# Fast-unit weight sums T1 and T3 of both FFN up-projections moved from GpSimd to the Vector engine

A Trainium2 kernel in raw Bass, reviewed for correctness before it was run.

## The reference

~~~python
import math
import jax, jax.numpy as jnp
from jax import lax
import numpy as np
D_MODEL = 1024
BATCH = 1
SEQ = 512
DEPTH = 1
CHUNK = 64
Q_BLOCK = 128
D_FF = 2816
EPS = 1e-6
GLA_HEADS = 4
GLA_DK = 48
GLA_DV = 96
GLA_RANK = 16
GLA_GATE_NORM = 16.0
DIFF_HEADS = 4
DIFF_DQK = 48
DIFF_DV = 96
CONV_DIM = 256
CONV_WIDTH = 3
NUM_BUCKETS = 32
MAX_DISTANCE = 128
GLA_WIDTH = GLA_HEADS * GLA_DV
DIFF_WIDTH = DIFF_HEADS * DIFF_DV
MIX_WIDTH = GLA_WIDTH + DIFF_WIDTH + CONV_DIM
IN_SPLITS = (GLA_HEADS * GLA_DK, GLA_HEADS * GLA_DK, GLA_WIDTH, GLA_RANK, GLA_WIDTH,
             DIFF_HEADS * 2 * DIFF_DQK, DIFF_HEADS * 2 * DIFF_DQK, DIFF_WIDTH,
             CONV_DIM, CONV_DIM, CONV_DIM)
N_IN = 3088
kernel_name = "hybrid_gla_diffattn_shortconv_macaron"
def rms_norm(x, g):
    xf = x.astype(jnp.float32)
    y = xf * lax.rsqrt(jnp.mean(xf * xf, axis=-1, keepdims=True) + EPS)
    return (y * g.astype(jnp.float32)).astype(x.dtype)
def swiglu(h, w_gate, w_up, w_down):
    return (jax.nn.silu(h @ w_gate) * (h @ w_up)) @ w_down
def t5_bucket(rel):
    nb = NUM_BUCKETS // 2
    max_exact = nb // 2
    ret = (rel > 0).astype(jnp.int32) * nb
    n = jnp.abs(rel)
    nf = jnp.maximum(n, 1).astype(jnp.float32)
    large = max_exact + (jnp.log(nf / max_exact) / math.log(MAX_DISTANCE / max_exact)
                         * (nb - max_exact)).astype(jnp.int32)
    large = jnp.minimum(large, nb - 1)
    return ret + jnp.where(n < max_exact, n, large)
def gla_chunked(q, k, v, g):
    Bsz, S, H, dk = q.shape
    dv = v.shape[-1]
    nc = S // CHUNK
    def to_chunks(t):
        return t.astype(jnp.float32).reshape(Bsz, nc, CHUNK, H, t.shape[-1]).transpose(1, 0, 3, 2, 4)
    qc = to_chunks(q) * (dk ** -0.5)
    kc, vc = to_chunks(k), to_chunks(v)
    bc = jnp.cumsum(to_chunks(g), axis=3)
    causal = jnp.tril(jnp.ones((CHUNK, CHUNK), bool))[:, :, None]
    def step(state, inp):
        qi, ki, vi, bi = inp
        diff = bi[:, :, :, None, :] - bi[:, :, None, :, :]
        decay = jnp.where(causal, jnp.exp(jnp.where(causal, diff, 0.0)), 0.0)
        scores = jnp.einsum('bhtk,bhtsk,bhsk->bhts', qi, decay, ki)
        b_last = bi[:, :, -1:, :]
        o = scores @ vi + jnp.einsum('bhtk,bhkv->bhtv', qi * jnp.exp(bi), state)
        state = (state * jnp.exp(b_last)[:, :, 0, :, None]
                 + jnp.einsum('bhsk,bhsv->bhkv', ki * jnp.exp(b_last - bi), vi))
        return state, o
    state0 = jnp.zeros((Bsz, H, dk, dv), jnp.float32)
    _, o = lax.scan(step, state0, (qc, kc, vc, bc))
    return o.transpose(1, 0, 3, 2, 4).reshape(Bsz, S, H, dv)
def diff_attention(q1, q2, k1, k2, v, lam, rel_bias):
    Bsz, H, S, d = q1.shape
    nq = S // Q_BLOCK
    scale = d ** -0.5
    kpos = jnp.arange(S)
    bias_table = rel_bias.astype(jnp.float32)
    def to_blocks(t):
        return t.reshape(Bsz, H, nq, Q_BLOCK, d).transpose(2, 0, 1, 3, 4)
    def one_block(args):
        i, q1b, q2b = args
        qpos = i * Q_BLOCK + jnp.arange(Q_BLOCK)
        bias = bias_table[t5_bucket(kpos[None, :] - qpos[:, None])].transpose(2, 0, 1)
        allowed = (kpos[None, :] // CHUNK) <= (qpos[:, None] // CHUNK)
        def attn_map(qb, kk):
            s = jnp.einsum('bhqd,bhkd->bhqk', qb, kk) * scale + bias
            return jax.nn.softmax(jnp.where(allowed, s, -jnp.inf), axis=-1)
        p = attn_map(q1b, k1) - lam * attn_map(q2b, k2)
        return jnp.einsum('bhqk,bhkv->bhqv', p, v)
    o = lax.map(one_block, (jnp.arange(nq), to_blocks(q1), to_blocks(q2)))
    return o.transpose(1, 2, 0, 3, 4).reshape(Bsz, H, S, v.shape[-1])
def short_conv(b_gate, c_gate, u, w):
    z = (c_gate * u).astype(jnp.float32)
    y = lax.conv_general_dilated(z, w.astype(jnp.float32)[:, None, :], window_strides=(1,),
                                 padding=[(CONV_WIDTH - 1, 0)],
                                 dimension_numbers=('NWC', 'WIO', 'NWC'),
                                 feature_group_count=CONV_DIM)
    return b_gate.astype(jnp.float32) * y
def hybrid_mixer(h, w_in, gk_up, gk_bias, gla_norm, lq1, lk1, lq2, lk2, diff_subln,
                 rel_bias, conv_w, w_out, lam_init):
    Bsz, S, _ = h.shape
    offsets = [int(o) for o in np.cumsum(IN_SPLITS)[:-1]]
    p = h @ w_in
    (gq, gk, gv, g_lr, g_gate, dq, dk, dv, cb, cc, ch) = jnp.split(p, offsets, axis=-1)
    g = jax.nn.log_sigmoid((g_lr @ gk_up + gk_bias).astype(jnp.float32)) / GLA_GATE_NORM
    o = gla_chunked(gq.reshape(Bsz, S, GLA_HEADS, GLA_DK), gk.reshape(Bsz, S, GLA_HEADS, GLA_DK),
                    gv.reshape(Bsz, S, GLA_HEADS, GLA_DV), g.reshape(Bsz, S, GLA_HEADS, GLA_DK))
    gla_out = (rms_norm(o, gla_norm)
               * jax.nn.silu(g_gate.astype(jnp.float32).reshape(Bsz, S, GLA_HEADS, GLA_DV))
               ).reshape(Bsz, S, GLA_WIDTH)
    def heads(t, d):
        return t.astype(jnp.float32).reshape(Bsz, S, DIFF_HEADS, d).transpose(0, 2, 1, 3)
    q = heads(dq, 2 * DIFF_DQK)
    k = heads(dk, 2 * DIFF_DQK)
    v = heads(dv, DIFF_DV)
    f32 = jnp.float32
    lam = (jnp.exp(jnp.sum(lq1.astype(f32) * lk1.astype(f32)))
           - jnp.exp(jnp.sum(lq2.astype(f32) * lk2.astype(f32))) + lam_init)
    o = diff_attention(q[..., :DIFF_DQK], q[..., DIFF_DQK:], k[..., :DIFF_DQK], k[..., DIFF_DQK:],
                       v, lam, rel_bias)
    diff_out = (rms_norm(o, diff_subln) * (1.0 - lam_init)).transpose(0, 2, 1, 3).reshape(Bsz, S, DIFF_WIDTH)
    conv_out = short_conv(cb, cc, ch, conv_w)
    mixed = jnp.concatenate([gla_out, diff_out, conv_out], axis=-1).astype(h.dtype)
    return mixed @ w_out
def setup_inputs(seed: int = 0) -> dict:
    key = jax.random.key(seed)
    ks = jax.random.split(key, 32)
    f32 = jnp.float32
    def nrm(i, shape, scale):
        return jax.random.normal(ks[i], shape, f32) * scale
    def gain(i, shape):
        return 1.0 + 0.02 * jax.random.normal(ks[i], shape, f32)
    L = DEPTH
    return {
        "x": nrm(0, (BATCH, SEQ, D_MODEL), 1.0),
        "ffn1_norm": gain(1, (L, D_MODEL)),
        "ffn1_gate": nrm(2, (L, D_MODEL, D_FF), D_MODEL ** -0.5),
        "ffn1_up": nrm(3, (L, D_MODEL, D_FF), D_MODEL ** -0.5),
        "ffn1_down": nrm(4, (L, D_FF, D_MODEL), D_FF ** -0.5),
        "mix_norm": gain(5, (L, D_MODEL)),
        "w_in": nrm(6, (L, D_MODEL, N_IN), D_MODEL ** -0.5),
        "gla_gk_up": nrm(7, (L, GLA_RANK, GLA_HEADS * GLA_DK), GLA_RANK ** -0.5),
        "gla_gk_bias": nrm(8, (L, GLA_HEADS * GLA_DK), 0.1),
        "gla_norm": gain(9, (L, GLA_DV)),
        "diff_lambda_q1": nrm(10, (L, DIFF_DQK), 0.1),
        "diff_lambda_k1": nrm(11, (L, DIFF_DQK), 0.1),
        "diff_lambda_q2": nrm(12, (L, DIFF_DQK), 0.1),
        "diff_lambda_k2": nrm(13, (L, DIFF_DQK), 0.1),
        "diff_subln": gain(14, (L, DIFF_DV)),
        "rel_bias": nrm(15, (NUM_BUCKETS, DIFF_HEADS), 0.5),
        "conv_w": nrm(16, (L, CONV_WIDTH, CONV_DIM), CONV_WIDTH ** -0.5),
        "w_out": nrm(17, (L, MIX_WIDTH, D_MODEL), MIX_WIDTH ** -0.5),
        "ffn2_norm": gain(18, (L, D_MODEL)),
        "ffn2_gate": nrm(19, (L, D_MODEL, D_FF), D_MODEL ** -0.5),
        "ffn2_up": nrm(20, (L, D_MODEL, D_FF), D_MODEL ** -0.5),
        "ffn2_down": nrm(21, (L, D_FF, D_MODEL), D_FF ** -0.5),
        "final_norm": gain(22, (D_MODEL,)),
    }
def reference(x, ffn1_norm, ffn1_gate, ffn1_up, ffn1_down, mix_norm, w_in, gla_gk_up,
              gla_gk_bias, gla_norm, diff_lambda_q1, diff_lambda_k1, diff_lambda_q2,
              diff_lambda_k2, diff_subln, rel_bias, conv_w, w_out, ffn2_norm, ffn2_gate,
              ffn2_up, ffn2_down, final_norm):
    for l in range(DEPTH):
        lam_init = 0.8 - 0.6 * math.exp(-0.3 * l)
        x = x + 0.5 * swiglu(rms_norm(x, ffn1_norm[l]), ffn1_gate[l], ffn1_up[l], ffn1_down[l])
        x = x + hybrid_mixer(rms_norm(x, mix_norm[l]), w_in[l], gla_gk_up[l], gla_gk_bias[l],
                             gla_norm[l], diff_lambda_q1[l], diff_lambda_k1[l], diff_lambda_q2[l],
                             diff_lambda_k2[l], diff_subln[l], rel_bias, conv_w[l], w_out[l],
                             lam_init).astype(x.dtype)
        x = x + 0.5 * swiglu(rms_norm(x, ffn2_norm[l]), ffn2_gate[l], ffn2_up[l], ffn2_down[l])
    return rms_norm(x, final_norm)
_drawn_inputs = setup_inputs
def setup_inputs(seed=0):
    import zlib
    import numpy as np
    out = dict(_drawn_inputs(seed))
    spreads = {}
    factors = {'ffn1_norm': 4.591,
     'gla_gk_bias': 4.232,
     'gla_norm': 8.0,
     'diff_subln': 7.666,
     'ffn2_norm': 8.0,
     'final_norm': 2.822}
    for name, (base, spread) in spreads.items():
        noise = np.random.default_rng([zlib.crc32(name.encode()), seed]).standard_normal(out[name].shape)
        drawn = base * np.exp(spread * noise) if base else spread * noise
        out[name] = __import__('jax').numpy.asarray(drawn.astype(out[name].dtype))
    for name, factor in factors.items():
        out[name] = (out[name] * factor).astype(out[name].dtype)
    return out
~~~

## The kernel before

This version passed the check below.

Parts that the change does not touch are left out, as marked.

~~~python
import math
from contextlib import ExitStack
import numpy as np
import concourse.bass as bass
from concourse import mybir
F32 = mybir.dt.float32
F32R = mybir.dt.float32r
U32 = mybir.dt.uint32
ACT = mybir.ActivationFunctionType
ALU = mybir.AluOpType
AX_X = mybir.AxisListType.X
P = 128
D = 1024
S = 512
FF = 2816
KT = D // P
FT = FF // P
NB = S // P
EPS = 1e-6
LAM_INIT = 0.8 - 0.6 * math.exp(0.0)
DK, DV, RANK = 48, 96, 16
HEADS = 4
COPIES = P // HEADS
CHUNK = 64
NCHUNK = S // CHUNK
GW = HEADS * DV
NEG = -1e30
UPW = KT * P
NATW = 3 * GW
SLOTW = max(UPW, NATW)
WARM_UP = 24
HALF = S // 2
HK = KT // 2
HW = HK * P
PLAIN = 4
FAST = FT - PLAIN
T1, T2, T3, T4, U2 = range(5)
GA, GB, GC = slice(T1, T3), slice(T3, T4), slice(T4, U2 + 1)
S1, S2, S3, S4 = range(4)
PAIR_SLABS = 6
DOWN_SLABS = PAIR_SLABS * KT // 2
DOWN_BANKS = [(6, 2), (4, 5)]
PIECES = 4
PIECEW = UPW // PIECES
NAT_DV, NAT_GV, NAT_GATE = range(3)
NAT_PARTS = [(0, 3), (3, 3), (6, 2)]
T_DQK, T_GQ, T_GK, T_CONV = 0, 8, 10, 12
N_T = 18
MIX = ([("N", NAT_DV, k, n) for k, n in NAT_PARTS] + [("T", t) for t in range(T_CONV)]
       + [("N", NAT_GV, k, n) for k, n in NAT_PARTS] + [("N", NAT_GATE, k, n) for k, n in NAT_PARTS]
       + [("T", t) for t in range(T_CONV, N_T)])
NMIX = len(MIX)
UP1 = 0
DN1 = UP1 + 2 * PLAIN + FAST
MX = DN1 + DOWN_SLABS
WO = MX + NMIX
UP2 = WO + KT
DN2 = UP2 + 2 * PLAIN + FAST
END = DN2 + DOWN_SLABS
def hook(j, half):
    return 2 * j + half
H_ATT = hook(5, 0)
UNITS = HEADS * NB
H_Z = hook(13, 0)
H_X = [hook(14, 1), hook(18, 0)]
H_L = [hook(17, 0), hook(20, 1)]
H_ONORM = hook(15, 0)
H_OTR = hook(16, 1)
H_U = hook(22, 0)
H_O = hook(24, 0)
H_GTR = hook(25, 1)
LEVELS = [32, 16, 8, 4, 2, 1]
L_DIAG, L_CUM, L_SUF = 6, 6, 7
L_ORDER = [L_DIAG] + list(range(6))
L_SPLIT = 4
FINAL_ON_DVE = [True, False, True, False, True, False, True, True]
HALF_BANK = [0, 1]
LAST_STAT = [7, 6]
LAST_MEAN, LAST_SPREAD = 4, 12
# ... lines 80 to 98 left out
def build_layer(nc, xT, up_w, down_w, t_w, nat_w, out_w, gains, gk_up, gk_bias, gla_gain, diff_gain,
                lam_qk, rel_bias, conv_w, onehot, decay_mats, level_masks, ident_c, out):
    tvec = nc.dram_tensor("bias_by_distance", (HEADS * COPIES, 5 * P), F32, kind="Internal")
    with ExitStack() as ctx:
        def sb(name, shape, dt=F32, stack=ctx):
            return stack.enter_context(nc.sbuf_tensor(name, shape, dt))
        def sem(name):
            return ctx.enter_context(nc.semaphore(name))
# ... lines 107 to 141 left out
        small = sb("small", [P, 160])
        with ExitStack() as st:
            dbias = sb("dbias", [P, HEADS, S], stack=st)
            dqk = sb("dqk", [P, 2, 2, S], stack=st)
# ... lines 146 to 156 left out
        x = sb("x", [P, KT, S])
        raw = sb("raw", [P, 2, SLOTW])
        rinv = sb("rinv", [P, S])
        sq_sum = sb("sq_sum", [P, S])
# ... lines 161 to 185 left out
        ps = ctx.enter_context(nc.psum_tensor("ps", [P, 8, S], F32))
        ps8 = ps[:, 4:6, :].rearrange("p a (m t) -> p (a m) t", t=P)
        STAT = 7
# ... lines 189 to 193 left out
        A_BANK, B_BANK, C_BANK = (0, 1), (2, 3), (4, 5)
        first_slabs = [(first_raw[:], first_hi[:], first_lo[:]), (raw[:, 1, :], w_hi[:, 1, :], w_lo[:, 1, :])]
        x_loaded = [sem(f"x_loaded{k}") for k in range(KT)]
        start_loaded = sem("start_loaded")
        mix_loaded, masks_loaded = sem("mix_loaded"), sem("masks_loaded")
        bias_stored = sem("bias_stored")
        bias_loaded = sem("bias_loaded")
        raw_loaded = [sem("raw_loaded0"), sem("raw_loaded1")]
        piece_loaded = [sem(f"piece_loaded{q}") for q in range(PIECES)]
        piece_hi, piece_lo = sem("piece_hi"), sem("piece_lo")
# ... lines 204 to 217 left out
        snap_ready = [sem(f"snap{i}_ready") for i in range(3)]
        u_loaded = [sem("u_loaded0"), sem("u_loaded1")]
        ga_hi, gb_hi, gc_hi = sem("ga_hi"), sem("gb_hi"), sem("gc_hi")
        ga_lo, gb_lo, gc_lo = sem("ga_lo"), sem("gb_lo"), sem("gc_lo")
        t1_ready, t2_ready, t3_ready, t4_ready = (sem(f"t{i}_ready") for i in (1, 2, 3, 4))
        c11_added, c11_scaled, c21_scaled = sem("c11_added"), sem("c11_scaled"), sem("c21_scaled")
        c12_done, c22_done = sem("c12_done"), sem("c22_done")
# ... lines 225 to 244 left out
        def level_bank(n):
            return 6 - 2 * (n % 7 // 2 % 2), n % 7 % 2 * NB * CHUNK
        def slot(s):
            return s % 2
        def loads(s):
            return 16 * (s // 2)
        @block.sync
        def _(sp):
            def load(s, src, n=0):
                if not (isinstance(n, int) and s + n < 3):
                    sp.wait_ge(lo_ready, n + (s - 1))
                w = slab_width(s)
                sp.dma_start(raw[:, slot(s), 0:w], src[:, 0:w]).then_inc(raw_loaded[slot(s)], 16)
            def load_unit(f, up0, b, i):
                v = 2 * i + b
                s = up0 + 2 * PLAIN + b
                load(s, up_w[f, v + PLAIN, 0], 2 * i)
                if isinstance(i, int) and i == 0:
                    sp.wait_ge(slab_used, up0 + 2)
                else:
                    sp.wait_ge(gc_lo, v + (FAST * f - 1))
                sp.dma_start(raw_u[:, b, :], up_w[f, v + PLAIN, 1]).then_inc(u_loaded[b], 16)
            def load_ffn(f, up0, dn0):
                for m in range(2 if up0 == 0 else 0, PLAIN):
                    for half in range(2):
                        load(up0 + 2 * m + half, up_w[f, m, half])
                for b in range(2):
                    load_unit(f, up0, b, 0)
                with sp.Fori(1, FAST // 2) as i:
                    for b in range(2):
                        load_unit(f, up0, b, i)
                for d in range(DOWN_SLABS):
                    if d < 2:
# ... lines 278 to 285 left out
            load(3, up_w[0, 1, 1])
            load_ffn(0, UP1, DN1)
            for j, kind in enumerate(MIX):
                if kind[0] == "T":
# ... lines 290 to 292 left out
                if j == 1:
                    sp.wait_ge(bias_stored, 16)
            with sp.Fori(0, KT // 2) as i:
                for half in range(2):
                    load(WO + half, out_w[2 * i + half], 2 * i)
            load_ffn(1, UP2, DN2)
            for c in range(2):
                for k in range(0, KT, 2):
                    on_dve, all_dve = sum(FINAL_ON_DVE[:k + 2]), sum(FINAL_ON_DVE)
                    sp.wait_ge(final_ready, c * all_dve + on_dve)
                    sp.wait_ge(pool_final, min(c * (KT - all_dve) + k + 2 - on_dve, 2 * (KT - all_dve)))
                    sp.dma_start(out[k:k + 2, :, half_tokens(c)].rearrange("k p s -> p k s"),
                                 x[:, k:k + 2, half_tokens(c)]).then_inc(out_stored, 16)
            sp.wait_ge(out_stored, 16 * KT)
        @block.gpsimd
        def _(pool):
            def square_tile(phase, k):
                n = KT * phase
                if isinstance(k, int) and k == 0:
                    pool.wait_ge(stat_ready, 2 * phase)
                    pool.tensor_tensor(sq_sum[:], x[:, 0, :], x[:, 0, :], ALU.mult).then_inc(sq_added, 1)
                    return
                pool.wait_ge(sq_added, n + k)
                tile_sq = lz[:, 0, :] if phase == 2 else sq[:]
                pool.tensor_tensor(tile_sq, x[:, k, :], x[:, k, :], ALU.mult).then_inc(squared, 1)
                pool.wait_ge(squared, (n - phase - (KT - 1)) + k)
                pool.tensor_tensor(sq_sum[:], sq_sum[:], tile_sq, ALU.add).then_inc(sq_added, 1)
            def square_phase(phase):
                pool.wait_ge(x_updated, KT * (phase - 1) + 1)
                square_tile(phase, 0)
                with pool.Fori(1, KT) as k:
                    pool.wait_ge(x_updated, k + (KT * (phase - 1) + 1))
                    square_tile(phase, k)
            pool.memset(ones[:], 1.0 / D).then_inc(consts_set, 1)
            pool.memset(eps_t[:], EPS).then_inc(consts_set, 1)
            pool.memset(one_t[:], 1.0).then_inc(consts_set, 1)
            def sums(f, up0, b, i):
                v = 2 * i + b
                s = up0 + 2 * PLAIN + b
                pool.wait_ge(raw_loaded[slot(s)], 16 * i + loads(s))
                pool.wait_ge(u_loaded[b], 16 * i + 16 * (FAST // 2 * f + 1))
                if not (isinstance(i, int) and v + f == 0):
                    pool.wait_ge(ga_lo, v + FAST * f)
                pool.tensor_tensor(t_raw[:, T1, :], raw[:, slot(s), 0:HW], raw_u[:, b, 0:HW], ALU.add)\
                    .then_inc(t1_ready, 1)
                if not (isinstance(i, int) and v + f == 0):
                    pool.wait_ge(gb_lo, v + FAST * f)
                pool.tensor_tensor(t_raw[:, T3, :], raw_u[:, b, 0:HW], raw_u[:, b, HW:UPW], ALU.add)\
                    .then_inc(t3_ready, 1)
            def unit_sums(f, up0):
                for b in range(2):
                    sums(f, up0, b, 0)
                with pool.Fori(1, FAST // 2) as i:
                    for b in range(2):
                        sums(f, up0, b, i)
            unit_sums(0, UP1)
            pool.wait_ge(start_dve, 2)
            pool.dma_start(tvec.ap(), tv_s).then_inc(bias_stored, 16)
            square_phase(1)
            pool.wait_ge(bias_stored, 16)
            pool.wait_ge(slab_used, MX)
            pool.wait_ge(x_updated, KT)
            for h in range(HEADS):
                for g in range(HEADS):
                    rows = bass.AP(tvec, h * COPIES * 5 * P + P - 1 - g * COPIES, [[5 * P - 1, COPIES], [1, S]])
                    pool.dma_start(dbias[g * COPIES:(g + 1) * COPIES, h, :], rows).then_inc(bias_loaded, 16)
            for dst, src in ((dmat_in, decay_mats), (bias_row, gk_bias), (gkup, gk_up)):
                pool.dma_start(dst, src).then_inc(mix_loaded, 16)
            pool.wait_ge(pv_done, UNITS)
            pool.dma_start(masks[:], level_masks).then_inc(masks_loaded, 16)
            for p in range(2):
                pool.wait_ge(decay_ready, NB * (p + 1))
                pool.wait_ge(tile_copied, T_GK + 2)
                for lv, hs in enumerate(LEVELS):
                    e, g = (a.rearrange("p (n two h) -> p n two h", two=2, h=hs)[:, :, 1, :]
                            for a in (e_dec[:, lv, :], gqk[:, p, :]))
                    pool.tensor_tensor(e, e, g, ALU.mult).then_inc(products_q_ready, 1)
            square_phase(2)
            unit_sums(1, UP2)
            for c in range(2):
                t = half_tokens(c)
                pool.wait_ge(rinv_ready, 4 + c)
                pool.wait_ge(xgain_ready, KT - 1)
                for k in range(KT):
                    if not FINAL_ON_DVE[k]:
                        pool.tensor_tensor(x[:, k, t], x[:, k, t], rinv[:, t], ALU.mult).then_inc(pool_final, 1)
        @block.tensor
        def _(pe):
            def wait_slab(s, n=0):
                pe.wait_ge(lo_ready, n + (s + 1))
            def three(out_ap, a, b, first, last, resumed=False):
                pe.matmul(out_ap, a[0], b[0], start=first, stop=False, skip_group_check=resumed)
                pe.matmul(out_ap, a[0], b[1], start=False, stop=False, skip_group_check=resumed)
                return pe.matmul(out_ap, a[1], b[0], start=False, stop=last, skip_group_check=resumed)
            def part(s, lo, hi):
                return w_hi[:, slot(s), lo:hi], w_lo[:, slot(s), lo:hi]
            def start_lambda():
                pe.wait_ge(rinv_ready, 1)
                pe.wait_ge(start_dve, 1)
                pe.matmul(ps[:, 7, 0:2], ones[0:DK, :], lamprod[:], start=True, stop=True).then_inc(start_mm, 1)
            def start_bias():
                pe.wait_ge(start_loaded, 16 * 7)
                pe.wait_ge(start_act, 1)
                for lo, hi in ((0, S), (S, 5 * P)):
                    last = pe.matmul(ps[:, 6 + lo // S, 0:hi - lo], relb[:], onehot_s[:, lo:hi],
                                     start=True, stop=True)
                last.then_inc(bias_mm, 1)
            def mean_squares(phase):
                pe.wait_ge(sq_added, KT * (phase + 1))
                for b in range(NB):
                    last = pe.matmul(ps[:, STAT, b:b + 1], sq_sum[:, b * P:(b + 1) * P], ones[:, 0:1],
                                     start=True, stop=True)
# ... lines 405 to 426 left out
            def product(s, bank, first_use, n=0, spread_at=None):
                wait_slab(s, n)
                for k in range(KT):
                    if k == spread_at:
                        spread_rms(0)
                    if first_use is not None:
                        pe.wait_ge(xg_lo_ready, first_use + k + 1)
                    last = three(ps[:, bank, :], part(s, k * P, (k + 1) * P), (xg_hi[:, k, :], xg_lo[:, k, :]),
                                 k == 0, k == KT - 1)
                return last
            def ffn_up(f, up0):
                phase = 2 * f
                def pair(m):
                    b = m % 2
                    first = m == 0
                    if m + f >= 2:
                        pe.wait_ge(gate_scaled, PLAIN * f + m - 1)
                        pe.wait_ge(h_ready, FT * f + m - 1)
                    g = up0 + 2 * m
                    last = product(g, b, KT * phase if first else None)
                    last.then_inc(slab_used, 1)
# ... lines 448 to 454 left out
                def blocks(bank, moving, hi, lo, first):
                    for j in range(HK):
                        c = slice(j * P, (j + 1) * P)
                        end = three(ps[:, bank, 0:HALF], (hi[:, c], lo[:, c]), moving[j],
                                    first and j == 0, j == HK - 1, not first)
                    return end
                def x_block(k0, t):
# ... lines 462 to 464 left out
                def m1_m2(i, b):
                    v = 2 * i + b
                    s = up0 + 2 * PLAIN + b
                    g_hi, g_lo = w_hi[:, slot(s), :], w_lo[:, slot(s), :]
                    if isinstance(i, int) and i == 0:
                        pe.wait_ge(gate_scaled, PLAIN * f + PLAIN - 1 + b)
                    else:
                        pe.wait_ge(c21_scaled, v + (FAST * f - 1))
                    wait_slab(s, 2 * i)
                    blocks(A_BANK[b], x_block(0, 0), g_hi[:, 0:HW], g_lo[:, 0:HW], True).then_inc(m1_done, 1)
                    if not (isinstance(i, int) and i == 0):
                        pe.wait_ge(c11_added, v + (FAST * f - 1))
                    blocks(C_BANK[b], x_block(HK, 0), g_hi[:, HW:UPW], g_lo[:, HW:UPW], True)\
                        .then_inc(slab_used, 1)
                def m4_m3(i, b):
# ... lines 480 to 487 left out
                def m6_m5_m7(i, b):
                    v = 2 * i + b
                    if isinstance(i, int) and v == 0:
                        pe.wait_ge(s_lo_ready, HK * (f + 1))
                    pe.wait_ge(ga_lo, v + (FAST * f + 1))
                    pe.wait_ge(snap_ready[0], v + (FAST * f + 1))
                    blocks(A_BANK[b], s_block(S2), sum_hi[:, T2, :], sum_lo[:, T2, :], False)\
                        .then_inc(m6_done, 1)
                    if isinstance(i, int) and i == 0:
                        pe.wait_ge(h_ready, FT * f + PLAIN - 1 + b)
                    else:
                        pe.wait_ge(c12_done, v + (FAST * f - 1))
                    blocks(B_BANK[b], s_block(S1), sum_hi[:, T1, :], sum_lo[:, T1, :], True)\
                        .then_inc(m5_done, 1)
                    pe.wait_ge(gb_lo, v + (FAST * f + 1))
                    pe.wait_ge(snap_ready[1], v + (FAST * f + 1))
                    blocks(A_BANK[b], s_block(S3), sum_hi[:, T3, :], sum_lo[:, T3, :], False)\
                        .then_inc(m7_done, 1)
                if f == 0:
                    first_pair()
                else:
                    pair(0)
                for m in range(1, PLAIN):
                    pair(m)
                    if f == 0 and m == 2:
# ... lines 513 to 518 left out
                if f == 0:
                    start_bias()
                with pe.Fori(1, FAST // 2) as i:
                    m1_m2(i, 0)
                    m4_m3(i - 1, 1)
# ... lines 524 to 803 left out
        def _(act):
# ... lines 805 to 808 left out
            def split_hi(s, n=0):
                if isinstance(s, int) and s >= END:
                    return
                if not (isinstance(n, int) and s + n < 3):
                    act.wait_ge(slab_used, n + (min(s, END - 2) - 1))
                act.wait_ge(raw_loaded[slot(s)], 8 * n + loads(s))
                w = slab_width(s)
                dst = w_hi[:, slot(s), 0:w]
                if isinstance(s, int) and isinstance(n, int) and s >= END - 3:
                    k = KT * (s - (END - 3))
                    dst = last_hi[:, k:k + w // P, :].rearrange("p k c -> p (k c)")
                act.activation(dst, raw[:, slot(s), 0:w], ACT.Copy).then_inc(hi_ready, 1)
            def operand_hi(phase, k, gi):
                act.activation(xg_hi[:, k, :], x[:, k, :], ACT.Copy, scale=gain[:, gi, bass.ds(k, 1)])\
# ... lines 823 to 847 left out
            def copy_rms(phase):
                act.wait_ge(stat_ready, 2 * phase + 2)
                act.activation(rinv[:], ps[:, STAT, :], ACT.Copy).then_inc(rinv_ready, 1)
            def ffn_up(f, up0):
                gi = 2 * f
                def pair(m):
# ... lines 854 to 856 left out
                    if m == 0:
# ... lines 858 to 862 left out
                        copy_rms(2 * f)
                    act.wait_ge(gate_scaled, PLAIN * f + m + 1)
                    act.activation(gate_s[:, m % 2, :], gate_s[:, m % 2, :], ACT.Silu).then_inc(silu_done, 1)
                    if m and m < PLAIN - 1:
# ... lines 867 to 878 left out
                def ga(i, b):
                    v = 2 * i + b
                    act.wait_ge(t2_ready, v + (FAST * f + 1))
                    if not (isinstance(i, int) and v + f == 0):
                        act.wait_ge(m5_done, v + FAST * f)
                    act.activation(sum_hi[:, GA, :], t_raw[:, GA, :], ACT.Copy).then_inc(ga_hi, 1)
                def gb(i, b):
                    v = 2 * i + b
                    act.wait_ge(t3_ready, v + (FAST * f + 1))
                    if not (isinstance(i, int) and v + f == 0):
                        act.wait_ge(m7_done, v + FAST * f)
                    act.activation(sum_hi[:, GB, :], t_raw[:, GB, :], ACT.Copy).then_inc(gb_hi, 1)
                def take(q, i, b, bank, done, used):
                    v = 2 * i + b
# ... lines 893 to 935 left out
            def split_h(f, kk):
                if kk == 0:
                    act.wait_ge(gc_lo, FAST * (f + 1) - 1)
                if kk == 2:
                    act.wait_ge(ga_lo, FAST * (f + 1))
                if kk == 4:
                    act.wait_ge(gc_lo, FAST * (f + 1))
# ... lines 943 to 1107 left out
            def out_tile(i, b):
                m = 2 * i + b
                if isinstance(i, int) and m >= KT - 2:
                    split_hi(WO + m + 2)
                else:
# ... lines 1113 to 1116 left out
            for b in range(2):
                out_tile(0, b)
            with act.Fori(1, KT // 2 - 1) as i:
                for b in range(2):
                    out_tile(i, b)
            for b in range(2):
                out_tile(KT // 2 - 1, b)
            ffn_up(1, UP2)
            ffn_down(1, DN2, None)
        @block.vector
        def _(dve):
# ... lines 1128 to 1132 left out
            def split_lo(s, n=0):
                if isinstance(s, int) and s >= END:
                    return
                dve.wait_ge(hi_ready, n + (s + 1))
                w = slab_width(s)
                lo, hi = w_lo[:, slot(s), 0:w], w_hi[:, slot(s), 0:w]
                if isinstance(s, int) and isinstance(n, int) and s >= END - 3:
                    k = KT * (s - (END - 3))
                    lo, hi = (t[:, k:k + w // P, :].rearrange("p k c -> p (k c)") for t in (last_lo, last_hi))
                dve.tensor_tensor(lo, raw[:, slot(s), 0:w], hi, ALU.subtract).then_inc(lo_ready, 1)
            def operand_lo(phase, k, gi):
                dve.wait_ge(xg_hi_ready, KT * phase + k + 1)
                dve.scalar_tensor_tensor(xg_lo[:, k, :], x[:, k, :], gain[:, gi, bass.ds(k, 1)], xg_hi[:, k, :],
                                         ALU.mult, ALU.subtract).then_inc(xg_lo_ready, 1)
            def final_sum(k):
                dve.wait_ge(final_squared, k + 1)
                if isinstance(k, int) and k == 0:
                    dve.wait_ge(stat_ready, 6)
                    dve.tensor_copy(sq_sum[:], sq[:]).then_inc(sq_added, 1)
                else:
                    dve.wait_ge(sq_added, 3 * KT + k)
                    dve.tensor_tensor(sq_sum[:], sq_sum[:], sq[:], ALU.add).then_inc(sq_added, 1)
            def invert(phase):
                dve.wait_ge(rms_ready, phase + 1)
                result(dve.reciprocal(rnat[:], rnat[:]))
                for b in range(NB):
                    last = dve.tensor_scalar(rinv[:, b * P:(b + 1) * P], ident[:], rnat[:, b:b + 1], float(D),
                                             ALU.mult, ALU.mult)
                last.then_inc(diag_ready, 1)
            def ffn_up(f, up0):
                gi = 2 * f
                def s_operands():
                    for j in range(HK):
                        dve.wait_ge(a1_ready, HK * f + j + 1)
                        dve.scalar_tensor_tensor(s_raw[:, j, S1, :], x[:, HK + j, HALF:S], gain[:, gi, HK + j:HK + j + 1],
                                                 a1[:, j, HALF:S], ALU.mult, ALU.subtract).then_inc(s_diff, 1)
                    dve.tensor_tensor(s_raw[:, :, S3, :], a1[:, :, 0:HALF], a1[:, :, HALF:S], ALU.subtract)
                    dve.wait_ge(s_diff, (HK + 1) * f + HK)
                    dve.scalar_tensor_tensor(s_raw[:, :, S2, :], s_raw[:, :, S1, :], -1.0, a1[:, :, 0:HALF],
                                             ALU.mult, ALU.subtract).then_inc(s_diff, 1)
                    dve.wait_ge(s_diff, (HK + 1) * (f + 1))
                    for j in range(HK):
                        dve.scalar_tensor_tensor(s_raw[:, j, S4, :], x[:, HK + j, 0:HALF],
                                                 neg_gain[:, gi, HK + j:HK + j + 1], s_raw[:, j, S2, :],
                                                 ALU.mult, ALU.subtract).then_inc(s_made, 1)
                def pair(m):
                    b = m % 2
                    s = up0 + 2 * m
                    if m == 0:
                        split_lo(s + (2 if f else 3))
                        invert(2 * f)
                        if f:
                            split_lo(s + 3)
                        dve.wait_ge(rinv_ready, 2 * f + 1)
                    dve.wait_ge(slab_used, s + 1)
                    dve.tensor_tensor(gate_s[:, b, :], ps[:, b, :], rinv[:], ALU.mult).then_inc(gate_scaled, 1)
                    if m == PLAIN - 1:
                        t2(0, 0)
                        t4(0, 0)
                    if m:
                        split_lo(s + 2)
                    if m == PLAIN - 1:
                        ga(0, 0)
                        gb(0, 0)
                    dve.wait_ge(slab_used, s + 2)
                    dve.wait_ge(silu_done, FT * f + m + 1)
                    dve.tensor_tensor(h[:, m, :], gate_s[:, b, :], ps[:, 2 + b, :], ALU.mult).then_inc(h_ready, 1)
                    if m and m < PLAIN - 1:
                        split_lo(s + 3)
                    if m == 1:
                        s_operands()
                    if m == 2:
                        for j in range(HK):
                            dve.wait_ge(s_hi_ready, HK * f + j + 1)
                            dve.tensor_tensor(s_lo[:, j, :, :], s_raw[:, j, :, :], s_hi[:, j, :, :], ALU.subtract)\
                                .then_inc(s_lo_ready, 1)
                def t2(i, b):
                    v = 2 * i + b
                    dve.wait_ge(t1_ready, v + (FAST * f + 1))
                    dve.tensor_tensor(t_raw[:, T2, :], t_raw[:, T1, :], raw_u[:, b, HW:UPW], ALU.add)\
                        .then_inc(t2_ready, 1)
                def t4(i, b):
                    v = 2 * i + b
                    dve.wait_ge(t3_ready, v + (FAST * f + 1))
                    dve.wait_ge(t2_ready, v + (FAST * f + 1))
                    dve.tensor_tensor(raw_u[:, b, 0:HW], t_raw[:, T2, :], raw[:, slot(up0 + 2 * PLAIN + b), HW:UPW],
                                      ALU.add).then_inc(t4_ready, 1)
                def ga(i, b):
                    dve.wait_ge(ga_hi, 2 * i + b + (FAST * f + 1))
                    dve.tensor_tensor(sum_lo[:, GA, :], t_raw[:, GA, :], sum_hi[:, GA, :], ALU.subtract)\
                        .then_inc(ga_lo, 1)
                def gb(i, b):
                    dve.wait_ge(gb_hi, 2 * i + b + (FAST * f + 1))
                    dve.tensor_tensor(sum_lo[:, GB, :], t_raw[:, GB, :], sum_hi[:, GB, :], ALU.subtract)\
                        .then_inc(gb_lo, 1)
                def gc(i, b):
                    dve.wait_ge(gc_hi, 2 * i + b + (FAST * f + 1))
                    dve.tensor_tensor(sum_lo[:, GC, :], raw_u[:, b, :].rearrange("p (a c) -> p a c", a=2),
                                      sum_hi[:, GC, :], ALU.subtract).then_inc(gc_lo, 1)
                def c22(i, b):
                    v = 2 * i + b
                    dve.wait_ge(snap_ready[2], v + (FAST * f + 1))
                    dve.scalar_tensor_tensor(h[:, PLAIN + v, HALF:S], ps[:, B_BANK[b], 0:HALF], -1.0, snap[:, 2, :],
                                             ALU.mult, ALU.subtract).then_inc(c22_done, 1)
                def c21(i, b):
                    v = 2 * i + b
                    dve.wait_ge(m4_done, v + (FAST * f + 1))
                    dve.tensor_tensor(gate_s[:, b, HALF:S], ps[:, A_BANK[b], 0:HALF], rinv[:, HALF:S], ALU.mult)\
                        .then_inc(c21_scaled, 1)
                def c12(i, b):
                    v = 2 * i + b
                    dve.wait_ge(m3_done, v + (FAST * f + 1))
                    dve.scalar_tensor_tensor(h[:, PLAIN + v, 0:HALF], ps[:, B_BANK[b], 0:HALF], -1.0, snap[:, 1, :],
                                             ALU.mult, ALU.subtract).then_inc(c12_done, 1)
                def gated(i, b):
                    v = 2 * i + b
                    dve.wait_ge(c12_done, v + (FAST * f + 1))
                    dve.wait_ge(c22_done, v + (FAST * f + 1))
                    dve.wait_ge(silu_done, v + (FT * f + PLAIN + 1))
                    dve.tensor_tensor(h[:, PLAIN + v, :], h[:, PLAIN + v, :], gate_s[:, b, :], ALU.mult)\
                        .then_inc(h_ready, 1)
                def unit(i, b, prev, following):
                    v = 2 * i + b
                    s = up0 + 2 * PLAIN + b
                    if prev:
                        c22(*prev)
                        ga(i, b)
                        gb(i, b)
                    dve.wait_ge(snap_ready[0], v + (FAST * f + 1))
                    dve.wait_ge(slab_used, 2 * i + (s + 1))
                    dve.tensor_tensor(gate_s[:, b, 0:HALF], ps[:, C_BANK[b], 0:HALF], snap[:, 0, :], ALU.add)\
                        .then_inc(c11_added, 1)
                    if following:
                        t2(*following)
                    dve.wait_ge(c11_added, v + (FAST * f + 1))
                    dve.tensor_tensor(gate_s[:, b, 0:HALF], gate_s[:, b, 0:HALF], rinv[:, 0:HALF], ALU.mult)\
                        .then_inc(c11_scaled, 1)
                    if prev:
                        c21(*prev)
                        c12(*prev)
                    gc(i, b)
                    if following:
                        t4(*following)
                    if prev:
                        gated(*prev)
                    if following:
                        split_lo(s + 1, 2 * i)
                    else:
                        split_lo(s + 2 * i + 1)
                for m in range(PLAIN):
                    pair(m)
                unit(0, 0, None, (0, 1))
                unit(0, 1, (0, 0), (1, 0))
                if f == 0:
                    start()
                with dve.Fori(1, FAST // 2 - 1) as i:
                    unit(i, 0, (i - 1, 1), (i, 1))
                    unit(i, 1, (i, 0), (i + 1, 0))
                last = FAST // 2 - 1
                unit(last, 0, (last - 1, 1), (last, 1))
                unit(last, 1, (last, 0), None)
                c22(last, 1)
                split_h(f, 0)
                split_h(f, 1)
                c21(last, 1)
                c12(last, 1)
                split_lo(up0 + 2 * PLAIN + FAST + 1)
                gated(last, 1)
            def split_h(f, kk):
                dve.wait_ge(h_hi_ready, FT * f + kk + 1)
                dve.tensor_tensor(h_lo[:, kk, :], h[:, kk, :], h_hi[kk], ALU.subtract).then_inc(h_lo_ready, 1)
            def update(k, bank, scale):
                dve.scalar_tensor_tensor(x[:, k, :], ps[:, bank, :], scale, x[:, k, :], ALU.mult, ALU.add)\
                    .then_inc(x_updated, 1)
            def ffn_down(f, dn0, gi):
                phase = 2 * f + 1
                def tile(m, used):
# ... lines 1310 to 1313 left out
                    dve.wait_ge(down_scaled, KT * f + m + 1)
                    dve.tensor_tensor(x[:, m, :], x[:, m, :], gate_s[:, b, :], ALU.add).then_inc(x_updated, 1)
                    if gi is None:
                        final_sum(m)
# ... lines 1318 to 1330 left out
                for d in range(3, DOWN_SLABS):
                    if dn0 + d + 2 < dn0 + DOWN_SLABS or gi is not None:
                        split_lo(dn0 + d + 2)
                    q, i = divmod(d, PAIR_SLABS)
# ... lines 1335 to 1344 left out
            def last_half(c):
# ... lines 1346 to 1349 left out
                dve.wait_ge(down_scaled, 2 * KT + c)
                dve.tensor_tensor(x[:, KT - 1, t], x[:, KT - 1, t], gate_s[:, 0, t], ALU.add).then_inc(x_updated, 1)
                dve.wait_ge(rms_ready, 4 + c)
                b = slice(half_blocks(c)[0], half_blocks(c)[-1] + 1)
# ... lines 1354 to 1375 left out
            for k in range(1, KT):
                dve.wait_ge(start_squared, k)
                dve.wait_ge(sq_added, k)
                dve.tensor_tensor(sq_sum[:], sq_sum[:], start_sq[k], ALU.add).then_inc(sq_added, 1)
            dve.wait_ge(gain_loaded, 16)
            dve.tensor_scalar(neg_gain[:], gain[:], -1.0, None, ALU.mult)
            dve.wait_ge(start_loaded, 16 * 7)
            dve.tensor_tensor(lamprod[:], lamin[:, 0:4:2], lamin[:, 1:4:2], ALU.mult).then_inc(start_dve, 1)
            def start():
# ... lines 1385 to 1392 left out
                result(dve.tensor_tensor(lam[:, 2:3], lam[:, 0:1], lam[:, 1:2], ALU.subtract))
                result(dve.tensor_scalar(lam[:, 3:4], lam[:, 2:3], LAM_INIT, None, ALU.add))
            ffn_up(0, UP1)
            ffn_down(0, DN1, 1)
            def copy_tile(t, j):
# ... lines 1398 to 1412 left out
            def attention_max(n):
# ... lines 1414 to 1419 left out
                for mp in range(2):
                    last = dve.tensor_tensor_reduce(
                        out=u[:, n % 3, mp, 0:w], in0=ps[:, 4 + mp, 0:w], in1=dbias[:, h, S - w:S], scale=1.0,
                        scalar=-3e38, op0=ALU.add, op1=ALU.max, accum_out=small[:, col + mp:col + mp + 1])
                last.then_inc(scores_read, 1)
                dve.wait_ge(scores_read, n + 1)
# ... lines 1426 to 1437 left out
            def gates():
                dve.wait_ge(z_ready, 1)
                dve.tensor_tensor(glog, ps[:, 4:6, :].rearrange("p a (b f) -> p (a b) f", f=2 * P),
                                  bias_row[:, None, :].to_broadcast([P, NB, 2 * P]), ALU.add).then_inc(z_added, 1)
                dve.wait_ge(z_act, 3)
                dve.scalar_tensor_tensor(glog_flat, glog_flat, 0.0, gate_tmp,
# ... lines 1444 to 1645 left out
def kernel(**inputs):
# ... lines 1647 to 1701 left out
    args = [nc.dram_tensor(n, v.shape, F32, kind="ExternalInput").ap() for n, v in arrays.items()]
    out = nc.dram_tensor("out", (KT, P, S), F32, kind="ExternalOutput").ap()
# ... lines 1704 to 1707 left out
~~~

## The change

The fast units of each FFN up-projection need four weight sums, T1, T3, T2 and T4. GpSimd made the first two and the Vector engine the last two, so every unit paid a handover between engines. The change makes all four on the Vector engine: new helpers `t1` and `t3` run just before `t2` for the following unit, and the GpSimd loop `unit_sums` goes away. The waits on the slab and `raw_u` loads move with the sums, and the waits on `ga_lo` and `gb_lo` are left to the Vector engine's own order.

~~~diff
--- before.py
+++ after.py
@@ -325,28 +325,8 @@
                     square_tile(phase, k)
             pool.memset(ones[:], 1.0 / D).then_inc(consts_set, 1)
             pool.memset(eps_t[:], EPS).then_inc(consts_set, 1)
             pool.memset(one_t[:], 1.0).then_inc(consts_set, 1)
-            def sums(f, up0, b, i):
-                v = 2 * i + b
-                s = up0 + 2 * PLAIN + b
-                pool.wait_ge(raw_loaded[slot(s)], 16 * i + loads(s))
-                pool.wait_ge(u_loaded[b], 16 * i + 16 * (FAST // 2 * f + 1))
-                if not (isinstance(i, int) and v + f == 0):
-                    pool.wait_ge(ga_lo, v + FAST * f)
-                pool.tensor_tensor(t_raw[:, T1, :], raw[:, slot(s), 0:HW], raw_u[:, b, 0:HW], ALU.add)\
-                    .then_inc(t1_ready, 1)
-                if not (isinstance(i, int) and v + f == 0):
-                    pool.wait_ge(gb_lo, v + FAST * f)
-                pool.tensor_tensor(t_raw[:, T3, :], raw_u[:, b, 0:HW], raw_u[:, b, HW:UPW], ALU.add)\
-                    .then_inc(t3_ready, 1)
-            def unit_sums(f, up0):
-                for b in range(2):
-                    sums(f, up0, b, 0)
-                with pool.Fori(1, FAST // 2) as i:
-                    for b in range(2):
-                        sums(f, up0, b, i)
-            unit_sums(0, UP1)
             pool.wait_ge(start_dve, 2)
             pool.dma_start(tvec.ap(), tv_s).then_inc(bias_stored, 16)
             square_phase(1)
             pool.wait_ge(bias_stored, 16)
@@ -367,9 +347,8 @@
                     e, g = (a.rearrange("p (n two h) -> p n two h", two=2, h=hs)[:, :, 1, :]
                             for a in (e_dec[:, lv, :], gqk[:, p, :]))
                     pool.tensor_tensor(e, e, g, ALU.mult).then_inc(products_q_ready, 1)
             square_phase(2)
-            unit_sums(1, UP2)
             for c in range(2):
                 t = half_tokens(c)
                 pool.wait_ge(rinv_ready, 4 + c)
                 pool.wait_ge(xgain_ready, KT - 1)
@@ -1186,8 +1165,10 @@
                         dve.wait_ge(rinv_ready, 2 * f + 1)
                     dve.wait_ge(slab_used, s + 1)
                     dve.tensor_tensor(gate_s[:, b, :], ps[:, b, :], rinv[:], ALU.mult).then_inc(gate_scaled, 1)
                     if m == PLAIN - 1:
+                        t1(0, 0)
+                        t3(0, 0)
                         t2(0, 0)
                         t4(0, 0)
                     if m:
                         split_lo(s + 2)
@@ -1205,8 +1186,17 @@
                         for j in range(HK):
                             dve.wait_ge(s_hi_ready, HK * f + j + 1)
                             dve.tensor_tensor(s_lo[:, j, :, :], s_raw[:, j, :, :], s_hi[:, j, :, :], ALU.subtract)\
                                 .then_inc(s_lo_ready, 1)
+                def t1(i, b):
+                    s = up0 + 2 * PLAIN + b
+                    dve.wait_ge(raw_loaded[slot(s)], 16 * i + loads(s))
+                    dve.wait_ge(u_loaded[b], 16 * i + 16 * (FAST // 2 * f + 1))
+                    dve.tensor_tensor(t_raw[:, T1, :], raw[:, slot(s), 0:HW], raw_u[:, b, 0:HW], ALU.add)\
+                        .then_inc(t1_ready, 1)
+                def t3(i, b):
+                    dve.tensor_tensor(t_raw[:, T3, :], raw_u[:, b, 0:HW], raw_u[:, b, HW:UPW], ALU.add)\
+                        .then_inc(t3_ready, 1)
                 def t2(i, b):
                     v = 2 * i + b
                     dve.wait_ge(t1_ready, v + (FAST * f + 1))
                     dve.tensor_tensor(t_raw[:, T2, :], t_raw[:, T1, :], raw_u[:, b, HW:UPW], ALU.add)\
@@ -1262,8 +1252,10 @@
                     dve.wait_ge(slab_used, 2 * i + (s + 1))
                     dve.tensor_tensor(gate_s[:, b, 0:HALF], ps[:, C_BANK[b], 0:HALF], snap[:, 0, :], ALU.add)\
                         .then_inc(c11_added, 1)
                     if following:
+                        t1(*following)
+                        t3(*following)
                         t2(*following)
                     dve.wait_ge(c11_added, v + (FAST * f + 1))
                     dve.tensor_tensor(gate_s[:, b, 0:HALF], gate_s[:, b, 0:HALF], rinv[:, 0:HALF], ALU.mult)\
                         .then_inc(c11_scaled, 1)
~~~

## The check

The check is the build for the chip, then a run in the instruction-level simulator with its race detector on. The run must end, and the outputs must be finite and agree with the reference within bounds. The ways it can end:

A. it passes
B. a data race: two accesses to the same memory (SBUF, PSUM or DRAM) that nothing orders, a PSUM bank conflict among them
C. a semaphore race: a wait that different increments can meet, or an increment or clear that is not ordered with a wait and can change what the wait sees
D. deadlock or hang: instructions wait on each other for ever, whether the build finds the cycle, the simulator stops, or the run times out
E. NaN or inf turns up in an output or on the way
F. wrong values: finite, but they differ from the reference by more than the check allows
G. a read of memory that was never written or still holds another tile's data, or an access out of bounds
H. the build refuses the kernel: no space, an operand or instruction that the hardware rules do not allow, or a check of the builder such as low-precision accumulation
I. the chip stops the program with an error

## The review, before the run

**t_raw T1 and T3 (least trusted).** The old Pool code held T1 behind `pool.wait_ge(ga_lo, v + FAST * f)` and T3 behind the matching `gb_lo` wait. Both waits are gone.

- In `unit(v)` the Vector order is now `ga(v)`, `gb(v)`, c11, `t1(v+1)`, `t3(v+1)`, `t2(v+1)`.
- ScalarE's reads of T1, T2 and T3 are closed, because `ga` and `gb` first wait for `ga_hi` and `gb_hi`.
- Among what remains is Vector reading T1 in `ga(v)` and Vector writing it in `t1(v+1)`. No semaphore covers this pair. `snap_ready[0]` and `slab_used` for v come from M1/M2, which do not need `ga_lo(v)`. For v ≥ 1 the `u_loaded` load for v+1 waits for `gc_lo(v-1)`, and for v = 0 it waits for `slab_used`.
- So the pair rests on one in-order queue, with the read ahead of the write and c11 between. The Trainium skill's "VectorE: DVE Perf Modes" page reports stale data for a same-engine read after write, not for a write after read.
- The visible old code always has a transitive path for such pairs, so it does not show how the detector judges this one.

**Read after write inside Vector.**
- T1 to T2: `dve.wait_ge(t1_ready, ...)` stays.
- T2 to T4: the `t2_ready` wait stays.
- `t4` overwrites `raw_u[:, b, 0:HW]`, which `t1` and `t3` read. It waits for `t3_ready` and `t2_ready`, so both reads are complete.

**Load waits.**
- FAST = 18. For f=0, v=0: s=8, so raw_loaded[0] ≥ 64, the loads of slabs 2, 4, 6 and 8. u_loaded[0] ≥ 16.
- For f=1 the u wait starts at 16·(9+1)=160, after nine loads per buffer in f=0.
- `following=(i+1,0)` gives 16·(i+1)+loads(s), matching the old `sums`.
- `t3` has no wait of its own but follows `t1`, which waited for the same `raw_u[b]`.

**Reuse of raw and raw_u.**
- The slot of slab s is reloaded once `lo_ready` shows `split_lo(s)` done. `t1` and `t4` for that slab precede `split_lo` in Vector order.
- `raw_u[b]` is reloaded after `gc_lo` of the same unit, later than `t1` and `t3`.
- No second DMA on either semaphore can be in flight at these waits, so partial increments cannot satisfy them.

**Deadlock.**
- `t1(v+1)` needs slab s(v+1), whose load waits for the split of s(v-1), done in unit v-2. It also needs `raw_u`, which for v ≥ 1 waits for `gc_lo(v-1)` from unit v-1. Both lie behind the Vector engine.
- At `pair(3)`, slab up0+8 needs `lo_ready` ≥ up0+7. `pair(2)` made the split of up0+6.
- The old `t2` blocked at the same place on the same loads.

**Counts.** `t1` and `t3` run once in `pair(PLAIN-1)` and once per unit with a `following`: 1 + 17 = 18 per FFN. `t1_ready` and `t3_ready` have one producer, as before.

**Pool after the removal.**
- The tvec store still waits for `start_dve` ≥ 2. It only moves earlier.
- `square_phase(1)` waits for `x_updated`, which Vector raises after all its unit work.
- The dbias loads still wait for `slab_used` ≥ MX and `x_updated` ≥ KT, which cover the new Vector writes.
- The final scaling waits for `rinv_ready` ≥ 4 and `xgain_ready`.

**Start of FFN2.** Vector first writes T1 in `pair(3)`, after `rinv_ready` ≥ 3. That depends on `mean_squares(2)`, hence on all Pool squares, and on the in-order mixer work of PE and ScalarE. Any mixer buffer sharing `t_raw` space should be finished.

**Build and numerics.**
- Shapes, fp32 types and start partitions are unchanged, and both inputs are SBUF tensors starting at partition 0.
- The helpers are defined before `pair` is called.
- The sums are the same fp32 additions.
- Each loop trip adds four register-valued waits, which is a small build risk.

The kept read-after-write waits and the dropped write-after-read waits form a consistent rule, which favours a pass.

A 0.66, B 0.22, C 0.02, D 0.04, E 0.01, F 0.02, G 0.01, H 0.02, I 0.00

Forecast: A

## The result

The version failed with a data race.

~~~text
RaceCondition: Single-core race (core 0)
WRITE(t_raw) without proper synchronization with prior op READ(t_raw) which is DVE instruction #63, but this WRITE is only synchronized with DVE instructions through #62.
Prior Instruction I-5901 : DVE TensorTensor wait:S[ga_hi]>=1 out=[dt.float32r@sum_lo_set:[[2560, 128], [1, 1024]]] in=[dt.float32@t_raw_set:[[1536, 128], [1, 1024]], dt.float32r@sum_hi_set:[[2560, 128], [1, 1024]]] op=AluOpType.subtract  update:S[ga_lo]++1
Current Instruction I-5912 : DVE TensorTensor wait:S[u_loaded1]>=16 out=[dt.float32@t_raw_set:[[1536, 128], [1, 512]]] in=[dt.float32@raw_set+1152:[[2304, 128], [1, 512]], dt.float32@raw_u_set+1024:[[2048, 128], [1, 512]]] op=AluOpType.add  update:S[t1_ready]++1
~~~

## The repair

A later version passed the same check. Against the failing version:

~~~diff
--- before.py
+++ after.py
@@ -1185,21 +1185,25 @@
                     if m == 2:
                         for j in range(HK):
                             dve.wait_ge(s_hi_ready, HK * f + j + 1)
                             dve.tensor_tensor(s_lo[:, j, :, :], s_raw[:, j, :, :], s_hi[:, j, :, :], ALU.subtract)\
                                 .then_inc(s_lo_ready, 1)
                 def t1(i, b):
                     s = up0 + 2 * PLAIN + b
                     dve.wait_ge(raw_loaded[slot(s)], 16 * i + loads(s))
                     dve.wait_ge(u_loaded[b], 16 * i + 16 * (FAST // 2 * f + 1))
+                    if not (isinstance(i, int) and 2 * i + b + f == 0):
+                        dve.wait_ge(ga_lo, 2 * i + b + FAST * f)
                     dve.tensor_tensor(t_raw[:, T1, :], raw[:, slot(s), 0:HW], raw_u[:, b, 0:HW], ALU.add)\
                         .then_inc(t1_ready, 1)
                 def t3(i, b):
+                    if not (isinstance(i, int) and 2 * i + b + f == 0):
+                        dve.wait_ge(gb_lo, 2 * i + b + FAST * f)
                     dve.tensor_tensor(t_raw[:, T3, :], raw_u[:, b, 0:HW], raw_u[:, b, HW:UPW], ALU.add)\
                         .then_inc(t3_ready, 1)
                 def t2(i, b):
                     v = 2 * i + b
                     dve.wait_ge(t1_ready, v + (FAST * f + 1))
                     dve.tensor_tensor(t_raw[:, T2, :], t_raw[:, T1, :], raw_u[:, b, HW:UPW], ALU.add)\
                         .then_inc(t2_ready, 1)
                 def t4(i, b):
                     v = 2 * i + b
~~~

## Which parts matter

Each of these was run through the same check:

- only the part of the repair at lines 1194 to 1194 (from `dve.tensor_tensor(t_raw[:, T1, :], raw[:, slot(s), 0:HW], raw_u[:, b, `) of the failing version: failed with a data race, as before
- only the part of the repair at lines 1197 to 1197 (from `dve.tensor_tensor(t_raw[:, T3, :], raw_u[:, b, 0:HW], raw_u[:, b, HW:U`) of the failing version: failed with a data race, as before

## Why

**The pair.** The helper `ga` reads T1 and T2 of `t_raw` in `dve.tensor_tensor(sum_lo[:, GA, :], t_raw[:, GA, :], sum_hi[:, GA, :], ALU.subtract)`. The new `t1` overwrites T1 for the next unit. Both now run on the Vector engine, and no wait that covers the read stands between it and the write.

**What the message names.**
- I-5901 waits for `S[ga_hi]>=1` and reads 1024 elements of `t_raw`. GA covers two blocks of HW = 512, and the wait value is 2·0+0+1 = 1, so it is `ga(0, 0)` of f=0, issued in `pair(3)`.
- I-5912 waits for `S[u_loaded1]>=16` and writes 512 elements at the start of `t_raw`. It reads `raw` at offset 1152 (slot 1, since SLOTW = 1152) and `raw_u` at 1024 (b = 1). It is `t1(0, 1)`, issued by `unit(0, 0, None, (0, 1))`.

**Why the detector stops at #62.** In `pair(3)` the Vector order is `t1`, `t3`, `t2`, `t4`, `split_lo(up0 + 8)`, `ga(0, 0)`, `gb(0, 0)`, then the product into `h`. `unit(0, 0)` then waits for `slab_used`. TensorE raises it after `wait_slab` has seen `lo_ready` from that `split_lo`.

That path covers Vector work up to the split, the instruction directly before `ga(0, 0)`. This fits "through #62" with `ga` as #63, although the numbering of the split is inferred. `snap_ready[0]` comes after M1, and the first visible TensorE wait on `ga_lo` is in `m6_m5_m7`. The waits on `raw_loaded` and `u_loaded` reach Vector work only through the loads' own waits (`lo_ready` up to the split of slab up0 + 7, and `slab_used` of an earlier pair), which lie before `ga(0, 0)`. So nothing before `t1(0, 1)` shows that `ga(0, 0)` has finished.

**What the old kernel had.** GpSimd waited for `ga_lo` at v + FAST·f before T1, and for `gb_lo` before T3. Those waits also ordered the Vector write of T2 behind `ga`, because `t2` waits for `t1_ready`. The change deleted them and left T1 and T3 with only program order on the Vector queue.

**The repair.** It restores both waits inside `t1` and `t3`.
- For `t1(0, 1)` the value is 2·0+1+0 = 1, met by `ga(0, 0)`. For the first unit of f=1 it is 18, the count of the whole first FFN.
- Each wait is met by an instruction earlier in Vector order, so it adds no cycle of waits.
- `t2` stays ordered through `t1_ready`.

Both parts are needed, as the runs show. With only the part in `t1`, `t3` still writes T3 unordered with the read in `gb`, which follows `ga` and is not covered by `ga_lo`. With only the part in `t3`, the wait comes after T1 has already been written. The messages of those two runs are not printed, so these pairs are read from the code.

The repair is a real order on completion, not a way of hiding the pair from the check. The passing version keeps the sums on Vector, the load waits, the counts and the removal of `unit_sums`; what it adds back is the two waits that went away with that loop.

**Not settled.** It is not shown whether one wait on `gb_lo` before `t1` would do for both, or whether issuing `t1` after the existing `c11_added` wait would. Neither was run.

## On a chip

Harm on a chip is not shown and looks unlikely: the read comes first in the one in-order Vector queue, and in the reported pair `gb`, the product into `h` and c11 lie between it and the write (in later units `gb` and c11). This rests on the code and on the Trainium skill's "VectorE: DVE Perf Modes", which says the next operation waits for the pipe to empty, but also that one which is not held starts earlier. Between two instructions that page reports stale data for a read after a write and gives no measurement of a write after a read, so a write after a read on one engine is neither proved safe nor proved harmful.

## The review in hindsight

The review found the exact pair and named it least trusted: "Vector reading T1 in `ga(v)` and Vector writing it in `t1(v+1)`. No semaphore covers this pair." It then forecast A with B at 0.22.

The step that went wrong was: "The kept read-after-write waits and the dropped write-after-read waits form a consistent rule, which favours a pass." A consistent pattern in the change was taken as evidence of what the detector accepts.

The review had itself noted that the old code "always has a transitive path for such pairs". That should have weighed the other way, since the change removed the only path. The claim also overlooked `square_tile`: there `pool.wait_ge(sq_added, n + k)` stands ahead of the product that rewrites `tile_sq`, which the same engine's preceding add has read. For k ≥ 2 this is a direct same-engine wait on a completed reader. It shows that the kernel did not leave that pair to program order, though on GpSimd.

The load counts, the deadlock trace and the read-after-write waits were right.

## What to carry to other kernels

When work moves from one engine to another, list every wait that the old place held and ask which pairs it ordered, including pairs on a third instruction reached through it. Becoming a same-engine pair does not remove the need: this race detector refused a write after a read on one in-order Vector queue, even with other instructions between them. For each rewriting compute instruction, check that a wait on the reader's completion, or for a pair on one engine a wait or an explicit drain, stands ahead of it, directly or through another wait (as `t2` has through `t1_ready`), and check each region rewritten separately, as neither of the two restored waits alone was enough here.
